# A change to a kernel

A Trainium2 kernel in raw Bass. Each change is traced through the code before it is run; then its result is given, and at the end why.

## The inputs

From the reference program:

~~~python
D_MODEL = 1024
BATCH = 1
SEQ = 512
DEPTH = 2
GRID_W = 64
CTX_LEN = 256
N_MIXERS = 3
DN_ALPHA = (2 * DEPTH) ** 0.25
DN_BETA = (8 * DEPTH) ** -0.25
LN_EPS = 1e-5
RK_HEAD = 64
RK_HEADS = D_MODEL // RK_HEAD
RK_DECAY_LORA = 64
RK_ICLR_LORA = 64
RK_GATE_LORA = 128
RK_DECAY_SCALE = math.exp(-0.5)
RK_GN_EPS = 64e-5
POOL_WINDOWS = (2, 4, 8, 16)
POOL_GROUP = D_MODEL // len(POOL_WINDOWS)
GDN_HEAD = 128
GDN_HEADS = D_MODEL // GDN_HEAD
GDN_CONV = 4
GDN_CHUNK = 64
GDN_NORM_EPS = 1e-6
GDN_IN = 4 * D_MODEL + 4 * GDN_HEADS
D_FF = 2816
N_EXPERTS = 8
TOP_K = 2
D_FF_EXPERT = 1408
N_RWKV_LAYERS = len(range(0, DEPTH, N_MIXERS))
N_POOL_LAYERS = len(range(1, DEPTH, N_MIXERS))
N_GDN_LAYERS = len(range(2, DEPTH, N_MIXERS))
N_DENSE_LAYERS = len(range(0, DEPTH, 2))
N_MOE_LAYERS = len(range(1, DEPTH, 2))
DEPTH_2 = 1
HEAD_DIM = 64
MIX_WIDTH = D_MODEL
WIDTH_A = MIX_WIDTH // 2
WIDTH_B = MIX_WIDTH - WIDTH_A
N_HEADS_A = WIDTH_A // HEAD_DIM
CONV_WIDTH = 3
def setup_inputs(seed=0):
    out = dict(first_inputs(seed))
    for name, value in second_inputs(seed + 1).items():
        if name != "x":
            out[name + "_2"] = value
    return out
def setup_inputs(seed=0):
    import zlib
    import numpy as np
    out = dict(_drawn_inputs(seed))
    spreads = {}
    factors = {'ctx': 5.675,
     'c_ctx': 5.844,
     'rk_w1': 3.408,
     'rk_w2': 3.507,
     'rk_k_k': 6.218,
     'rk_lnx_g': 3.09,
     'rk_lnx_b': 8.0,
     'moe_router_b': 5.662,
     'norm1_g_2': 3.198,
     'q_norm_a_2': 8.0,
     'k_norm_a_2': 8.0,
     'q_norm_b_2': 8.0,
     'k_norm_b_2': 8.0,
     'lambda_q1_2': 3.799,
     'lambda_k1_2': 3.555,
     'lambda_q2_2': 4.277,
     'lambda_k2_2': 3.64,
     'conv_b_2': 5.056}
    for name, (base, spread) in spreads.items():
        noise = np.random.default_rng([zlib.crc32(name.encode()), seed]).standard_normal(out[name].shape)
        drawn = base * np.exp(spread * noise) if base else spread * noise
        out[name] = jnp.asarray(drawn.astype(out[name].dtype))
    for name, factor in factors.items():
        out[name] = (out[name] * factor).astype(out[name].dtype)
    return out
~~~

## The kernel

This version passes the check below. Parts that the changes do not touch are left out, as marked.

~~~python
from contextlib import ExitStack
import numpy as np
from concourse import mybir
from concourse.bass import AP, IndirectOffsetOnAxis, ds
F32 = mybir.dt.float32
I32 = mybir.dt.int32
F32R = mybir.dt.float32r
ALU = mybir.AluOpType
ACT = mybir.ActivationFunctionType
AX = mybir.AxisListType.X
P = 128
D = 1024
KT = D // P
SEQ = 512
# ... lines 15 to 20 left out
NE = 8
FE = 1408
ET = FE // P
TT = SEQ // P
ITEMS = 2 * SEQ // P + NE - 1
# ... lines 26 to 33 left out
GRID_W = 64
CH = 64
# ... lines 36 to 40 left out
PADW = 8
# ... lines 42 to 58 left out
class Marks:
    def __init__(self, sem, names, first=0):
        self.sem, self.names, self.next, self.first = sem, list(names), 0, first
        assert len(set(self.names)) == len(self.names)
    def at(self, name, it=0):
        return it * len(self.names) + self.names.index(name) + (1 + self.first)
    def trips(self, it):
        return it * len(self.names) + self.first
    def begin(self, eng):
        eng.sem_inc(self.sem, self.first)
    def did(self, name):
        assert self.names[self.next % len(self.names)] == name, (name, self.names[self.next % len(self.names)])
        self.next += 1
        return self.sem, 1
class Ring:
    def __init__(self, nc, ctx):
        with nc.sbuf_tensor("w_ring_parts", [P, SLOTS * SLOT], F32R) as self.parts:
# ... lines 76 to 90 left out
    def end(self, n, drains_per_chunk=1):
# ... lines 92 to 95 left out
class Split:
    def __init__(self, nc, ctx, ring, name, width):
        self.nc, self.ring, self.width = nc, ring, width
        hi, lo = (ctx.enter_context(nc.sbuf_tensor(f"sb_{q}_{name}", [P, SLOTS, width], F32R)) for q in ("hi", "lo"))
# ... lines 100 to 127 left out
    def end(self, n):
# ... lines 129 to 131 left out
class Stream:
    EARLY, HALF = 9, FT // 2
    def __init__(self, kernel, ctx, name, up=FT):
        self.nc, self.ring, self.name, self.UP = kernel.nc, kernel.ring, name, up
        self.hi, self.lo = ([ctx.enter_context(self.nc.sbuf_tensor(f"sb_{q}_{name}{i}", [P, 2 * KT * P], F32R)) for i in range(2)]
                            for q in ("hi", "lo"))
        self.w_hi, self.w_lo, self.half, self.x_hi, self.x_lo = (
            kernel.sem(f"{name}_{q}") for q in ("weights_leading", "weights_rest", "half_used", "hidden_leading", "hidden_rest"))
# ... lines 140 to 145 left out
    def leading(self, act, item):
        n, at, width = self.where(item)
        before = item - 2
        if 0 <= before:
            if before >= self.UP and (before - self.UP) % 2 == 0:
                act.wait_ge(self.half, (before - self.UP) // 2 + 1)
# ... lines 152 to 157 left out
        n, at, width = self.where(item)
# ... lines 159 to 161 left out
    def up(self, pe, ps, n, hi, lo, entered=None):
# ... lines 163 to 199 left out
class Entry:
    def __init__(self, kernel, ctx, name, src, own, gamma, beta, layer, scale, shift, SQ, R, H, HH=None, HL=None):
        self.k, self.nc, self.src, self.own, self.SQ, self.R, self.H, self.HH, self.HL = kernel, kernel.nc, src, own, SQ, R, H, HH, HL
        self.gamma, self.beta, self.center = gamma, beta, beta is not None
        self.by, self.plus = (kernel.mod[:, layer, at:at + KT, 0] for at in (scale, shift))
# ... lines 205 to 211 stand in the diff
        self.dve_m = kernel.marks(name + "_dve", (["s01", "s23", "s03"] + [f"c{k}" for k in range(KT)] if center else
                                                  ["q7", "q6", "s67", "q5", "s57"]) + ["by"] + ["scaled"] * center + ["plus", "rec"]
                                  + [x for k in range(KT + 2) for x in [f"n{k}"] * (k < KT) + [f"h{k - 2}"] * (k >= 2 and k % 2 == 0)]
                                   * (HH is not None))
    def pool(self):
        if self.center:
            self.nc.gpsimd.tensor_tensor(self.SQ[:, 2, :], self.src[:, 4, :], self.src[:, 5, :], ALU.add).then_inc(
                *self.pool_m.did("s45"))
    def tensor(self, pe, idle=None):
        ps, src, SQ, mean = self.k.ps, self.src, self.SQ, self.k.con("mean")
        if self.center:
            for x, part in enumerate((src[:, 6, :], src[:, 7, :], SQ[:, 2, :], SQ[:, 0, :])):
                if x == 2:
                    pe.wait_ge(self.pool_m.sem, self.pool_m.at("s45"))
                if x == 3:
                    pe.wait_ge(self.dve_m.sem, self.dve_m.at("s03"))
                last = pe.matmul(ps[:, 6, :], mean, part, start=(x == 0), stop=(x == 3))
# ... lines 229 to 240 stand in the diff
            if self.center:
                act.wait_ge(dve_m.sem, dve_m.at(f"c{k}"))
# ... lines 243 to 249 stand in the diff
        S, dve_m, act_m = self.nc.scalar, self.dve_m, self.act_m
        self.scalar_sums(act, weights)
        for k in range(KT):
            act.wait_ge(dve_m.sem, dve_m.at(f"n{k}"))
            S.activation(self.HH[:, k, :], self.own[:, k, :], ACT.Identity, bias=self.cols[:, 1, k:k + 1],
                         scale=self.cols[:, 0, k:k + 1]).then_inc(self.k.s_hi, 1)
            if k % 2:
                S.activation(self.H[:, k, :], self.own[:, k, :], ACT.Identity, bias=self.cols[:, 1, k:k + 1],
                             scale=self.cols[:, 0, k:k + 1]).then_inc(*act_m.did(f"h{k}"))
        if self.center:
            for k in range(KT):
                S.activation(self.k.X[:, k, :], self.own[:, k, :], ACT.Identity, bias=self.beta[:, k:k + 1],
                             scale=self.gamma[:, k:k + 1]).then_inc(*act_m.did(f"x{k}"))
    def vector_sums(self, dve, weights):
        V, SQ, R, src, own, dve_m, act_m, ps = (self.nc.vector, self.SQ, self.R, self.src, self.own, self.dve_m, self.act_m, self.k.ps)
        if self.center:
            for a, b in ((0, 1), (2, 3)):
                V.tensor_tensor(SQ[:, a // 2, :], src[:, a, :], src[:, b, :], ALU.add).then_inc(*dve_m.did(f"s{a}{b}"))
            dve.wait_ge(dve_m.sem, dve_m.at("s23"))
            V.tensor_tensor(SQ[:, 0, :], SQ[:, 0, :], SQ[:, 1, :], ALU.add).then_inc(*dve_m.did("s03"))
            dve.wait_ge(self.pe_m.sem, self.pe_m.at("mean"))
            for k in range(KT):
                V.tensor_tensor(src[:, k, :], src[:, k, :], ps[:, 6, :], ALU.subtract).then_inc(*dve_m.did(f"c{k}"))
        else:
            for k, total in ((7, None), (6, "s67"), (5, "s57")):
                V.tensor_tensor(SQ[:, k, :], src[:, k, :], src[:, k, :], ALU.mult).then_inc(*dve_m.did(f"q{k}"))
                if total:
                    dve.wait_ge(dve_m.sem, dve_m.at(f"q{k}"))
                    V.tensor_tensor(SQ[:, 7, :], SQ[:, 7, :], SQ[:, k, :], ALU.add).then_inc(*dve_m.did(total))
        V.tensor_tensor(self.cols[:, 0, :], self.gamma, self.by, ALU.mult).then_inc(*dve_m.did("by"))
        if self.center:
            V.tensor_tensor(self.cols[:, 1, :], self.beta, self.by, ALU.mult).then_inc(*dve_m.did("scaled"))
            dve.wait_ge(dve_m.sem, dve_m.at("scaled"))
            V.tensor_tensor(self.cols[:, 1, :], self.cols[:, 1, :], self.plus, ALU.add).then_inc(*dve_m.did("plus"))
        else:
# ... lines 285 to 294 stand in the diff
                dve.wait_ge(act_m.sem, act_m.at(f"h{k}"))
            else:
                dve.wait_ge(self.k.s_hi, self.k.parted + k + 1)
                V.tensor_scalar(self.H[:, k, :], own[:, k, :], self.cols[:, 0, k:k + 1], self.cols[:, 1, k:k + 1], ALU.mult,
                                ALU.add).then_inc(*dve_m.did(f"h{k}"))
                dve.wait_ge(dve_m.sem, dve_m.at(f"h{k}"))
# ... lines 301 to 307 stand in the diff
    def __init__(self, kernel, src, gamma, beta, layer, scale, shift, SQ, R):
        self.k, self.nc, self.src, self.gamma, self.beta, self.SQ, self.R = kernel, kernel.nc, src, gamma, beta, SQ, R
# ... lines 310 to 316 stand in the diff
    def pool(self):
        self.nc.gpsimd.tensor_tensor(self.SQ[:, 2, :], self.src[:, 4, :], self.src[:, 5, :], ALU.add).then_inc(
            *self.pool_m.did("s45"))
    def tensor(self, pe, idle):
        ps, src, SQ, mean = self.k.ps, self.src, self.SQ, self.k.con("mean")
        for x, part in enumerate((src[:, 6, :], src[:, 7, :], SQ[:, 2, :], SQ[:, 0, :])):
            if x == 2:
                pe.wait_ge(self.pool_m.sem, self.pool_m.at("s45"))
            if x == 3:
                pe.wait_ge(self.dve_m.sem, self.dve_m.at("s03"))
            last = pe.matmul(ps[:, 6, :], mean, part, start=(x == 0), stop=(x == 3))
# ... lines 328 to 335 stand in the diff
        for k in range(KT):
            act.wait_ge(dve_m.sem, dve_m.at(f"c{k}"))
# ... lines 338 to 344 stand in the diff
                         scale=self.gamma[:, k:k + 1]).then_inc(*act_m.did(f"x{k}"))
    def vector(self, dve, weights):
        V, src, SQ, R, ps, dve_m, act_m = self.nc.vector, self.src, self.SQ, self.R, self.k.ps, self.dve_m, self.act_m
        for a, b in ((0, 1), (2, 3)):
            V.tensor_tensor(SQ[:, a // 2, :], src[:, a, :], src[:, b, :], ALU.add).then_inc(*dve_m.did(f"s{a}{b}"))
        dve.wait_ge(dve_m.sem, dve_m.at("s23"))
        V.tensor_tensor(SQ[:, 0, :], SQ[:, 0, :], SQ[:, 1, :], ALU.add).then_inc(*dve_m.did("s03"))
        dve.wait_ge(self.pe_m.sem, self.pe_m.at("mean"))
        for k in range(KT):
# ... lines 354 to 363 stand in the diff
            V.tensor_scalar(self.k.H[:, k, :], self.k.X[:, k, :], mod[:, self.layer, self.scale + k, 0:1],
                            mod[:, self.layer, self.shift + k, 0:1], ALU.mult, ALU.add).then_inc(*dve_m.did(f"h{k}"))
def with_next(n, s, trip, c, f):
# ... lines 367 to 382 left out
def project(pe, ring, ps, n, m_tiles, k_tiles, moving, width=BANK, between=None):
# ... lines 384 to 393 left out
class Kernel:
# ... lines 395 to 398 left out
    def sb(self, ctx, name, *shape):
        return ctx.enter_context(self.nc.sbuf_tensor("sb_" + name, [P, *shape], F32))
    def right(self, ctx, name):
        return ctx.enter_context(self.nc.sbuf_tensor("sb_" + name, [P, KT, SEQ], F32, side="right"))
    def before(self, name, *shape):
        with self.nc.sbuf_tensor(f"sb_{name}", [P, *shape], F32) as early:
            pass
        return early
    def shared(self, ctx, name, *shape):
        with self.nc.sbuf_tensor(f"sb_{name}", [P, *shape], F32) as whole:
            pass
        return whole, ctx.enter_context(self.nc.sbuf_tensor(f"sb_{name}_rest", [P, *shape], F32R))
    def marks(self, name, names, first=0):
        return Marks(self.sem(name), names, first)
    def sem(self, name):
        sem = self.nc.alloc_semaphore(name=name)
# ... lines 415 to 423 left out
    def con(self, name, i=0, n=P):
        a = CONST[name][0] + i
        return self.cst[:, a:a + n] if a < KEPT else self.masks[:, a - KEPT:a - KEPT + n]
# ... lines 427 to 432 stand in the diff
            ctx = self.ctx
            self.ring = Ring(nc, ctx)
            self.par = self.sb(ctx, "params", NCOL)
            self.cst = self.sb(ctx, "consts", KEPT)
            self.mod = self.sb(ctx, "mod", 3, 48, 2)
            self.tiny = self.sb(ctx, "tiny", 8)
            self.cs = self.sb(ctx, "c_silu", 3, KT, 2)
            self.ps = ctx.enter_context(nc.psum_tensor("ps", [P, 8, BANK], F32))
# ... lines 441 to 445 left out
            self.X = self.sb(ctx, "x", KT, SEQ)
# ... lines 447 to 460 left out
    def rwkv(self):
        YG = xr = self.B0
        with ExitStack() as mix:
# ... lines 464 to 467 left out
            with ExitStack() as parts:
                XKL, XVL, XVH = (parts.enter_context(self.nc.sbuf_tensor(f"sb_{n}", [P, KT, TOK], F32R)) for n in ("xk_lo", "xv_lo", "xv_hi"))
# ... lines 470 to 475 left out
    def opening(self, h, xx, xk, xv, xr, TW, TA, TG, s_wr, KV1, s_kst, XKL, XVL, XVH):
        nc, A, ring, ps, mod = self.nc, self.A, self.ring, self.ps, self.mod
        S, V, G = nc.scalar, nc.vector, nc.gpsimd
        NR, NADA = KT // 2, 8
        R = SEQ // GRID_W
# ... lines 481 to 485 left out
        dve_m = self.marks("mix_dve", [f"{q}{k}" for q in ("xw", "xa", "xk") for k in range(KT)] + ["xg"]
                           + [f"xv{k}" for k in range(KT)] + ["xr"])
        pe_m = self.marks("mix_pe", [f"{q}{k}" for q in ("w", "a") for k in range(KT)] + ["g"])
        act_m = self.marks("mix_act", ["w", "a", "g"])
# ... lines 490 to 498 left out
        with ExitStack() as st:
            KV0, row = self.sb(st, "kv0", 2, TOK), self.sb(st, "ada_row", 4, BANK)
            KV = (KV0, KV1)
            XKH = st.enter_context(nc.sbuf_tensor("sb_xk_hi", [P, KT, TOK], F32R))
            XH, XL, whole = (XKH, XVH), (XKL, XVL), (xk, xv)
            lw = [b[:, :, :].rearrange("p a n -> p (a n)")[:, 0:KT * P] for b in (KV0, KV1, row)]
            first = [ring.buf[s][:, 0:2048] for s in range(3)]
# ... lines 506 to 513 left out
            with nc.Block() as block:
                @block.sync
                def _(sp):
                    sp.dma_start(self.par[:, :], A["params"]).then_inc(s_par, 16)
                    for c in range(NADA):
                        sp.dma_start(first[c], A["w_ada"][c]).then_inc(s_in[c], 16)
# ... lines 520 to 605 left out
                def _(act):
# ... lines 607 to 626 left out
                    def features(m):
                        for k in range(KT):
                            act.wait_ge(dve_m.sem, dve_m.at(f"x{'kv'[m]}{k}") if m == 0 else dve_m.at("xr"))
                            S.activation(XH[m][:, k, :], whole[m][:, k, :], ACT.Copy).then_inc(s_xh[m], 1)
# ... lines 631 to 778 left out
    def pairs(self, TW, TA, TG, YG, xr, s_wr, s_kst):
        nc, A, ring, ps = self.nc, self.A, self.ring, self.ps
        V, S, G = nc.vector, nc.scalar, nc.gpsimd
        N, QUADS = KT, NCH // 4
# ... lines 783 to 842 left out
        for p in range(N):
            rec = [x for q in range(QUADS) for x in quad(QUADS * p + q)]
# ... lines 845 to 859 left out
            first, turn, stop = 4, ends[0], len(rec) - 16
# ... lines 861 to 898 left out
        with ExitStack() as st:
# ... lines 900 to 931 left out
            with nc.Block() as block:
# ... lines 933 to 967 left out
                def _(pool):
                    def feature(x, p):
# ... lines 970 to 973 left out
                        def own(name):
# ... lines 975 to 1066 left out
                def _(pe):
# ... lines 1068 to 1104 left out
                                pe.wait_ge(o_act.sem, o_act.at("root", p - 2))
# ... lines 1106 to 1110 left out
                            pe.wait_ge(o_act.sem, o_act.at("root", p - 2))
# ... lines 1112 to 1120 left out
                                    pe.wait_ge(f_act.sem, f_act.at("root", p + 2))
# ... lines 1122 to 1126 left out
                    for kind, p, x in plan:
# ... lines 1128 to 1159 left out
                        def at(d):
                            return slice(chunk_at(n, d), chunk_at(n, d) + CH)
# ... lines 1162 to 1167 left out
                                pe.wait_ge(f_pool.sem, f_pool.at("R", p))
# ... lines 1169 to 1182 left out
                        elif head == "trans":
# ... lines 1184 to 1191 left out
                            for d in range(2):
                                first = min(chunk_at(n, d), chunk_at(n + 1, d))
# ... lines 1194 to 1261 left out
                def _(act):
# ... lines 1263 to 1324 left out
                    def output(x, p):
# ... lines 1326 to 1328 left out
                        if x == "root":
                            act.wait_ge(o_pe.sem, o_pe.at("var", p))
# ... lines 1331 to 1383 left out
                def _(dve):
                    def feature(x, p):
                        u = p % 2
                        if x.startswith("scan"):
                            d, c = int(x[4]), int(x[6])
                            lo, hi = SC_CUTS[c]
                            if c == 0:
# ... lines 1391 to 1393 left out
                                if p:
                                    dve.wait_ge(f_pool.sem, f_pool.at("R", p - 1))
# ... lines 1396 to 1398 left out
                        if x.startswith("rec"):
                            lo, hi = REC_CUTS[int(x[3])]
                            dve.wait_ge(f_act.sem, f_act.at("root", p))
# ... lines 1402 to 1410 left out
                    def output(x, p):
                        if x == "yc":
                            dve.wait_ge(o_pe.sem, o_pe.at("mean", p))
                            return V.tensor_tensor(YS[:, 1, :], YS[:, 0, :], ps[:, 6, :], ALU.subtract)
                        lo, hi = OUT_CUTS[int(x[3])]
                        dve.wait_ge(o_act.sem, o_act.at("root", p))
# ... lines 1417 to 1419 left out
                    for kind, p, x in plan:
# ... lines 1421 to 1433 left out
                        if head == "score" and p == 0 and n == 0:
                            dve.wait_ge(s_mask, MASKS * 16)
                            V.tensor_tensor(mL[:, :, :, :].rearrange("p l d n -> p (l d) n"), mL[:, :, :, :].rearrange("p l d n -> p (l d) n"),
                                            id2[:, :].unsqueeze(1).broadcast_to([P, 12, CH]), ALU.add).then_inc(s_diag, 1)
# ... lines 1438 to 1456 left out
                        elif head == "Z":
                            dve.wait_ge(pe_c.sem, pe_c.at(x, p))
                            end = PE2[:, u, 0, chunk_at(n, 0) // CH:chunk_at(n, 0) // CH + 1]
# ... lines 1460 to 1468 left out
    def residual(self, name, src, n, m_tiles, k_tiles, moving, layer, gate, alpha, load_x=None, parts=False):
# ... lines 1470 to 1482 left out
    def residual_block(self, name, src, n, m_tiles, k_tiles, moving, layer, gate, alpha, load_x, split):
        nc, ring, ps, X = self.nc, self.ring, self.ps, self.X
        T = X if alpha is None else self.T
        V = nc.vector
# ... lines 1487 to 1489 left out
        with nc.Block() as block:
            @block.sync
            def _(sp):
                if load_x is not None:
                    sp.dma_start(X[:, :, :], load_x).then_inc(s_x, 16)
# ... lines 1495 to 1511 left out
            def _(act):
                if split:
                    for k in range(k_tiles):
                        nc.scalar.activation(split.x_hi[:, k, :], split.whole[k], ACT.Copy).then_inc(self.s_hi, 1)
# ... lines 1516 to 1519 left out
                if alpha is not None:
                    nc.scalar.activation(T[:, :, :], X[:, :, :], ACT.Copy, scale=alpha).then_inc(s_a, 1)
# ... lines 1522 to 1548 left out
    def norm(self, name, src, gamma, beta, layer, scale, shift):
        with ExitStack() as st:
            SQ, R = self.sb(st, name + "sq", KT, SEQ), self.sb(st, name + "r", SEQ)
            whole = Norm(self, src, gamma, beta, layer, scale, shift, SQ, R)
            with self.nc.Block() as block:
                @block.gpsimd
                def _(pool):
# ... lines 1556 to 1562 stand in the diff
                @block.vector
                def _(dve):
                    whole.vector(dve, lambda: None)
    def rwkv_out(self):
        self.residual("wo", self.A["w_o"], 4, 2, KT, lambda k: self.B0[:, k, :], 0, 16, ALPHA, load_x=self.A["xT"], parts=True)
    def ffn(self):
        nc, A, ring, ps, H, X, mod = self.nc, self.A, self.ring, self.ps, self.H, self.X, self.mod
        S, V = nc.scalar, nc.vector
# ... lines 1571 to 1577 left out
        with ExitStack() as st:
            HID, REST = self.shared(st, "hid", FT, SEQ)
            G, ACC = self.sb(st, "silu", SLOTS, SEQ), self.sb(st, "ada_acc", 2, BANK)
# ... lines 1581 to 1614 left out
            HH, HL = FEAT[:, 0:KT, :], FEAT[:, KT:2 * KT, :]
            NORM = self.before("ffn_squares", KT + 1, SEQ)
            EARLY = st.enter_context(nc.sbuf_tensor("sb_ffn_early", [P, flow.EARLY, SEQ], F32R))
            enter = Entry(self, st, "ln00", self.T, self.T, self.col("lng", 0, 8), self.col("lnb", 0, 8), 0, 32, 24,
# ... lines 1619 to 1623 left out
            def whole(k):
                return HID[:, k, :]
            with nc.Block() as block:
# ... lines 1627 to 1661 left out
                def _(act):
                    enter.scalar(act, lambda: flow.leading(act, 0))
                    for s, trip, c in steps(FT):
# ... lines 1665 to 1667 left out
                        if c == 12:
                            act.wait_ge(enter.act_m.sem, enter.act_m.at(f"x{KT - 1}"))
                            S.activation(X[:, :, :], X[:, :, :], ACT.Copy, scale=ALPHA).then_inc(s_scaled, 1)
# ... lines 1671 to 1680 left out
                def _(dve):
                    enter.vector(dve, lambda: flow.rest(dve, 0))
                    dve.wait_ge(enter.act_m.sem, enter.act_m.at(f"x{KT - 1}"))
                    for s, trip, c in steps(FT):
# ... lines 1685 to 1690 left out
                        V.tensor_tensor(whole(c), G[:, s, :], ps[:, 2 * s + 1, :], ALU.mult).then_inc(ring.drained[s], 1)
# ... lines 1692 to 1718 left out
    def pool(self):
        nc, ring, ps, X, T = self.nc, self.ring, self.ps, self.X, self.T
        V, S = nc.vector, nc.scalar
        R, WIDE = SEQ // GRID_W, GRID_W + 2 * PADW
# ... lines 1723 to 1726 left out
        dve_m = self.marks("pool_dve", [f"n{k}" for k in order] + [x for g in groups for x in
                                                                  [f"s{g}.{i}" for i in range(g + 1)] + [f"mean{g}", f"pooled{g}"]] + ["gps"])
        act_m = self.marks("pool_act", [f"h{k}" for k in order] + [f"x{k}" for k in order])
        Q = self.B0
        with ExitStack() as st:
# ... lines 1732 to 1734 left out
            NORM = self.sb(st, "pool_squares", KT + 1, SEQ)
            enter = Entry(self, st, "ln01", X, X, self.col("lng", 8, 8), self.col("lnb", 8, 8), 1, 8, 0,
# ... lines 1737 to 1739 left out
            with nc.Block() as block:
# ... lines 1741 to 1744 left out
                def _(pool):
                    enter.pool()
# ... lines 1747 to 1749 left out
                def _(act):
                    enter.scalar_sums(act, lambda: None)
                    for k in order:
                        act.wait_ge(dve_m.sem, dve_m.at(f"n{k}"))
                        S.activation(pad[:, k, :, inside], grid(X[:, k, :]), ACT.Identity, bias=enter.cols[:, 1, k:k + 1],
                                     scale=enter.cols[:, 0, k:k + 1]).then_inc(*act_m.did(f"h{k}"))
                    for k in order:
                        S.activation(X[:, k, :], X[:, k, :], ACT.Identity, bias=enter.beta[:, k:k + 1],
                                     scale=enter.gamma[:, k:k + 1]).then_inc(*act_m.did(f"x{k}"))
                    for k in order:
                        act.wait_ge(act_m.sem, act_m.at(f"x{k}"))
# ... lines 1761 to 1767 stand in the diff
                        pe.wait_ge(dve_m.sem, dve_m.at(f"pooled{g}"))
                        for m in range(2):
                            for k in range(2):
# ... lines 1771 to 1774 left out
                @block.vector
                def _(dve):
                    def mine(name):
# ... lines 1778 to 1784 stand in the diff
                        a = pad[:, 2 * g:2 * g + 2, :, :]
                        for i, (lo, back, ahead) in enumerate(((1, 1, 0), (2, 1, 1), (4, 2, 2), (8, 4, 4))[0:g + 1]):
                            b = sums[i % 2]
                            hi = WIDE - ahead - (0, 1, 2, 4)[i]
# ... lines 1789 to 1796 left out
                        for j in range(2):
                            last = V.tensor_tensor(grid(Q[:, 2 * g + j, :]), a[:, j, :, inside],
                                                   self.con("rcnt", g * GRID_W, GRID_W).unsqueeze(1).broadcast_to(
                                                       [P, R, GRID_W]), ALU.mult)
                        last.then_inc(*dve_m.did(f"mean{g}"))
                        mine(f"mean{g}")
# ... lines 1803 to 1824 left out
    def experts(self):
        nc, A, ring, ps, H = self.nc, self.A, self.ring, self.ps, self.H
        HT, EXTRA = self.T, ITEMS - NE
# ... lines 1828 to 1834 left out
        s_exp, s_number, s_lt = self.sem("router_exp"), self.sem("row_numbers"), self.sem("logits_turned")
        V, S = nc.vector, nc.scalar
# ... lines 1837 to 1849 left out
        pe_m = trip_marks("moe_pe", [f"up{c}" for c in range(5)] + ["t0", "up5", "up6", "t1", "up7", "t2", "x0", "x1"]
                          + [f"down{j}" for j in range(DOWN)])
        act_m = trip_marks("moe_act", [f"silu{c}" for c in range(5)] + ["t0", "silu5", "silu6", "t1", "silu7", "t2", "x0", "x1"]
                           + [f"y{j}" for j in range(DOWN)])
        dve_m = trip_marks("moe_dve", [f"hid{c}" for c in range(5)] + ["t0", "hid5", "hid6", "t1", "hid7", "t2", "x0", "x1"])
# ... lines 1855 to 1857 left out
        with ExitStack() as st:
# ... lines 1859 to 1861 left out
            G, HR = self.sb(st, "esilu", 2, HCOL), self.sb(st, "hid_rows", FE)
            YO = self.sb(st, "y_rows_out", D)
            (XH, XL), (HH, HL) = parted("x_feat", KT, P), parted("hid_feat", 12, P)
            with nc.sbuf_tensor("sb_moe_w_first", [P, SLOT], F32):
                SQ = self.before("moe_squares", KT + 1, SEQ)
            WH, WL = parted("moe_w", SLOTS, SLOT)
            whole = Norm(self, self.T, self.col("lng", 16, 8), self.col("lnb", 16, 8), 1, 32, 24, SQ[:, 0:KT, :], SQ[:, KT, :])
            raw = [*ring.buf, *(t[:, :, :].rearrange("p k n -> p (k n)")[:, 0:SLOT] for t in (self.B0, self.H, self.T))]
            L = self.sb(st, "logit", TT, NE)
# ... lines 1871 to 1873 left out
            rank, E, Z, mx, first, second, sel, row, tmp, tmp2, tmp3, tmp4, jump = (
# ... lines 1875 to 1878 left out
            before, steps = G[:, 0, 0:P], self.sb(st, "steps", 4 + ITEMS)
            cnt, nt, start, end, base = (self.sb(st, n, NE) for n in ("rcntx", "rnt", "rstart", "rend", "rbase"))
# ... lines 1881 to 1884 left out
            number = HR[:, EXTRA * NE:EXTRA * NE + P]
# ... lines 1886 to 1889 left out
            with nc.Block() as block:
# ... lines 1891 to 1893 left out
                def _(sp):
# ... lines 1895 to 1904 left out
                    sp.dma_start(rb[:, :], A["router_b"].broadcast_to([P, NE])).then_inc(s_rc, 16)
                    sp.dma_start(low[:, :], A["tie_mask"].broadcast_to([P, NE * NE])).then_inc(s_rc, 16)
                    sp.dma_start(before[:, :], A["before"]).then_inc(s_rc, 16)
                    sp.dma_start(steps[:, :], A["steps"].broadcast_to([P, 4 + ITEMS])).then_inc(s_rc, 16)
# ... lines 1909 to 1932 left out
                def _(pe):
                    def turn_x(half):
                        for k in range(4):
                            at = (4 * half + k) * P
                            last = pe.transpose(ps[:, XB[half], k * P:(k + 1) * P], XI[:, at:at + P], self.con("id"))
                        return last
                    def turn_hidden(b, i):
                        pe.wait_ge(dve_m.sem, dve_m.at(f"hid{min(UP - 1, ((4 * b + 4) * P - 1) // HCOL)}", i))
                        for k in range(4 * b, min(4 * b + 4, ET)):
                            last = pe.transpose(ps[:, HTB[b], (k % 4) * P:(k % 4 + 1) * P], HR[:, k * P:(k + 1) * P],
                                                self.con("id"))
                        last.then_inc(*pe_m.did(f"t{b}"))
                    def three(out, x_hi, x_lo, w_hi, w_lo, first, end):
                        pe.matmul(out, x_lo, w_hi, start=first, stop=False)
                        pe.matmul(out, x_hi, w_lo, start=False, stop=False)
# ... lines 1948 to 1954 stand in the diff
                        last = pe.matmul(ps[0:NE, 4, :], rw[:, k * NE:(k + 1) * NE], H[:, k, :], start=(k == 0), stop=(k == KT - 1))
                    last.then_inc(s_l, 1)
                    for t in range(TT):
                        for g in range(2):
# ... lines 1959 to 1961 left out
                            for k in range(4):
                                last = pe.transpose(ps[:, n % 4, k * P:(k + 1) * P], H[:, 4 * g + k, t * P:(t + 1) * P],
                                                    self.con("id"))
                            last.then_inc(s_tr, 1)
                            if n == 1:
                                pe.wait_ge(route.sem, route.at("flat"))
                                for u in range(TT):
                                    last = pe.matmul(ps[:, 6, u * NE:(u + 1) * NE], flat[0:NE, u * P:(u + 1) * P],
                                                     self.con("id")[0:NE, 0:NE], start=True, stop=True)
                                last.then_inc(s_lt, 1)
                    pe.wait_ge(route.sem, route.at("sel"))
                    for t in range(TT):
                        for u in range(t + 1):
                            last = pe.matmul(ps[:, 7, t * NE:(t + 1) * NE], before[:, :] if u == t else self.con("ones"),
# ... lines 1976 to 2081 left out
                def _(dve):
# ... lines 2083 to 2096 left out
                    def mine(name):
                        dve.wait_ge(route.sem, route.at(name))
                    did = route.did
# ... lines 2100 to 2106 stand in the diff
                    V.tensor_tensor(L[:, :, :], ps[:, 6, 0:TT * NE].rearrange("p (t e) -> p t e", e=NE),
                                    rb[:, :].unsqueeze(1).broadcast_to([P, TT, NE]), ALU.add).then_inc(*did("lg"))
                    mine("lg")
                    other = L[:, :, :].unsqueeze(2).broadcast_to(full)
                    own = L[:, :, :].unsqueeze(3).broadcast_to(full)
                    V.tensor_tensor(cmp[:, :, :, :], other, own, ALU.is_gt).then_inc(*did("gt"))
                    V.tensor_tensor(eq[:, :, :, :], other, own, ALU.is_equal).then_inc(*did("eq"))
                    mine("eq")
                    tie = low[:, :].rearrange("p (a b) -> p a b", b=NE).unsqueeze(1).broadcast_to(full)
# ... lines 2116 to 2121 left out
                    V.tensor_scalar(first[:, :, :], rank[:, :, :], 0.5, None, ALU.is_lt).then_inc(*did("first"))
                    V.tensor_scalar(sel[:, :, :], rank[:, :, :], 1.5, None, ALU.is_lt).then_inc(*did("sel"))
                    mine("sel")
                    V.tensor_tensor(second[:, :, :], sel[:, :, :], first[:, :, :], ALU.subtract).then_inc(*did("second"))
# ... lines 2126 to 2137 left out
                    V.tensor_tensor(c3[:, :, :], cnt[:, :].unsqueeze(2).broadcast_to([P, NE, 3]),
                                    steps[:, 1:4].unsqueeze(1).broadcast_to([P, NE, 3]), ALU.is_gt).then_inc(*did("gtc"))
# ... lines 2140 to 2148 left out
                    V.tensor_tensor(end[:, :], start[:, :], nt[:, :], ALU.add).then_inc(*did("end"))
                    V.tensor_reduce(it[:, ITEMS + 1:ITEMS + 2], nt[:, :], AX, ALU.add).then_inc(*did("total"))
                    mine("total")
                    V.tensor_tensor(ge[:, :, :], steps[:, 4:4 + EXTRA].unsqueeze(2).broadcast_to([P, EXTRA, NE]),
                                    end[:, :].unsqueeze(1).broadcast_to([P, EXTRA, NE]), ALU.is_ge).then_inc(*did("ge"))
# ... lines 2154 to 2175 left out
                    V.tensor_tensor(tmp3[:, :, :], row[:, :, :], first[:, :, :], ALU.mult).then_inc(*did("ra0"))
# ... lines 2177 to 2191 left out
                    V.reciprocal(mx[:, :, 1:2], mx[:, :, 1:2]).then_inc(*did("rec"))
                    mine("rec")
                    V.tensor_tensor(E[:, :, :], E[:, :, :], mx[:, :, 1:2].broadcast_to([P, TT, NE]), ALU.mult).then_inc(*did("gate"))
                    mine("gate")
                    V.tensor_tensor(tmp[:, :, :], E[:, :, :], first[:, :, :], ALU.mult).then_inc(*did("ga0"))
# ... lines 2197 to 2247 left out
    def collect(self):
        nc, A, ps, T, X = self.nc, self.A, self.ps, self.T, self.X
        V, S = nc.vector, nc.scalar
# ... lines 2251 to 2253 left out
        dve_m = self.marks("collect_dve", [f"{q}{t}" for t in range(TT) for q in ("a", "b")])
        with nc.Block() as block:
# ... lines 2256 to 2263 left out
            def _(act):
                S.activation(T[:, :, :], X[:, :, :], ACT.Copy, scale=ALPHA).then_inc(s_t, 1)
# ... lines 2266 to 2293 left out
    def attention(self):
        nc, A, ring, ps, X, T, H, mod = self.nc, self.A, self.ring, self.ps, self.X, self.T, self.H, self.mod
        V, S = nc.vector, nc.scalar
        with ExitStack() as st:
            NORM = self.before("qkv_squares", KT + 1, SEQ)
# ... lines 2299 to 2309 left out
    def qkv(self, QK, VV, lam, NORM, s_g):
        nc, A, ring, ps, H = self.nc, self.A, self.ring, self.ps, self.H
        V, S = nc.vector, nc.scalar
        NV = 4
        s_vo, s_sq, s_sum, s_root, s_rec = (self.sem(f"qkv_{q}") for q in ("vout", "sq", "sums", "root", "rec"))
        s_sel, s_sp, s_nn = self.sem("head_sums_in"), self.sem("qk_spread"), self.sem("qk_normed")
        lam_d, lam_p, lam_a = self.marks("lam_dve", ["prod", "sub", "lam"]), self.sem("lam_pe"), self.sem("lam_act")
# ... lines 2317 to 2320 left out
        with nc.sbuf_tensor("sb_qkv_hh", [P, KT, SEQ], F32R, side="right") as HH:
            with nc.sbuf_tensor("sb_qkv_hl", [P, KT, SEQ], F32R, side="right") as HL:
                pass
        self.T, self.B0 = self.right(self.t, "t_more"), self.right(self.b, "b0_more")
        with ExitStack() as st:
            SQ, R = H, self.sb(st, "qk_r", SEQ)
# ... lines 2327 to 2329 left out
            enter = Entry(self, st, "rms1", self.X, H, self.col("n1g", 0, 8), None, 2, 8, 0, NORM[:, 0:KT, :], NORM[:, KT, :], H, HH, HL)
            with nc.Block() as block:
# ... lines 2332 to 2352 left out
                def _(pe):
# ... lines 2354 to 2366 left out
                    def squares(lo, hi):
# ... lines 2368 to 2480 left out
    def heads(self, QK, VV, lam, O, s_g):
        nc, ps = self.nc, self.ps
        V, S, G = nc.vector, nc.scalar, nc.gpsimd
# ... lines 2484 to 2507 left out
        pe_m, act_m, dve_m = self.marks("at_pe", pe_names), self.marks("at_act", act_names), self.marks("at_dve", dve_names)
        pool_m = self.marks("at_pool", ["q0.1", "q0.0"] + pool_names)
        with ExitStack() as st:
# ... lines 2511 to 2517 left out
            PR, ON, R = self.sb(st, "pr", 6, SEQ), self.sb(st, "on", 2, SEQ), self.sb(st, "on_r", SEQ)
# ... lines 2519 to 2691 left out
    def convffn(self):
        nc, A, ring, ps, X, H, mod = self.nc, self.A, self.ring, self.ps, self.X, self.H, self.mod
        V, S = nc.vector, nc.scalar
# ... lines 2695 to 2699 left out
        with ExitStack() as st:
# ... lines 2701 to 2704 left out
            HH = st.enter_context(nc.sbuf_tensor("sb_conv_hh", [P, KT, SEQ], F32R))
            NORM = self.before("conv_squares", KT + 1, SEQ)
            EARLY = st.enter_context(nc.sbuf_tensor("sb_conv_early", [P, flow.EARLY, SEQ], F32R))
            self.h.close()
            HL = self.h.enter_context(nc.sbuf_tensor("sb_conv_hl", [P, KT, SEQ], F32R, side="right"))
            enter = Entry(self, st, "rms2", X, H, self.col("n2g", 0, 8), None, 2, 32, 24, NORM[:, 0:KT, :], NORM[:, KT, :], H, HH, HL)
# ... lines 2711 to 2718 left out
            def whole(k):
# ... lines 2720 to 2929 left out
def kernel(**inputs):
# ... lines 2931 to 2942 left out
~~~

## The check

Each version is built for the chip and then run in the instruction-level simulator with its race detector on. The run must end, and the outputs must be finite and agree with the reference within bounds. A version can fail by a data race, a semaphore race, a deadlock, NaN or inf, wrong values, a read of memory that it has not written, or a refusal by the build. The simulator fills memory that was never written with NaN and refuses most reads of bytes that still belong to an earlier tile.

## Change 1, to the kernel above

~~~diff
--- before.py
+++ after.py
@@ -205,7 +205,7 @@
         self.cols = kernel.sb(ctx, name + "_cols", 2, KT)
         self.squares = range(KT if self.center else 5)
         center = self.center
-        self.pe_m = kernel.marks(name + "_pe", ["mean"] * center + ["var"])
+        self.pe_m = kernel.marks(name + "_pe", ["mean"] * center + ["var", "wide"])
         self.pool_m = kernel.marks(name + "_pool", ["s45"] * center)
         self.act_m = kernel.marks(name + "_act", [f"q{k}" for k in self.squares] + ["root"] + [f"h{k}" for k in range(1, KT, 2)] * (HH is not None)
                                   + [f"x{k}" for k in range(KT)] * (center and HH is not None))
@@ -229,12 +229,16 @@
             last.then_inc(*self.pe_m.did("mean"))
         for k in self.squares:
             pe.wait_ge(self.act_m.sem, self.act_m.at(f"q{k}"))
-            last = pe.matmul(ps[:, 7, :], mean, SQ[:, k, :], start=(k == 0), stop=(k == KT - 1))
+            last = self.k.token_sums(pe, SQ[:, k, :], k == 0, k == KT - 1)
         if not self.center:
             pe.wait_ge(self.dve_m.sem, self.dve_m.at("s57"))
-            last = pe.matmul(ps[:, 7, :], mean, SQ[:, 7, :], start=False, stop=True)
+            last = self.k.token_sums(pe, SQ[:, 7, :], False, True)
         last.then_inc(*self.pe_m.did("var"))
-        self.k.keep_warm(pe, *(idle or (5, 7 if self.center else 9)))
+        bank, products = idle or (5, 5)
+        self.k.keep_warm(pe, bank, 2)
+        pe.wait_ge(self.dve_m.sem, self.dve_m.at("rec"))
+        self.k.token_spread(pe, self.R).then_inc(*self.pe_m.did("wide"))
+        self.k.keep_warm(pe, bank, products)
     def scalar_sums(self, act, weights):
         S, dve_m, act_m = self.nc.scalar, self.dve_m, self.act_m
         for k in self.squares:
@@ -243,7 +247,7 @@
             S.activation(self.SQ[:, k, :], self.src[:, k, :], ACT.Square).then_inc(*act_m.did(f"q{k}"))
         weights()
         act.wait_ge(self.pe_m.sem, self.pe_m.at("var"))
-        S.activation(self.R[:, :], self.k.ps[:, 7, :], ACT.Sqrt,
+        S.activation(self.R[:, 0:TT], self.k.token_means(), ACT.Sqrt,
                      bias=self.k.tiny[:, 0:1] if self.center else self.k.tiny[:, 2:3]).then_inc(*act_m.did("root"))
         act.wait_ge(dve_m.sem, dve_m.at("plus"))
     def scalar(self, act, weights):
@@ -285,10 +289,10 @@
             V.tensor_copy(self.cols[:, 1, :], self.plus).then_inc(*dve_m.did("plus"))
         weights()
         dve.wait_ge(act_m.sem, act_m.at("root"))
-        V.reciprocal(R[:, :], R[:, :]).then_inc(*dve_m.did("rec"))
-        dve.wait_ge(dve_m.sem, dve_m.at("rec"))
+        V.reciprocal(R[:, 0:TT], R[:, 0:TT]).then_inc(*dve_m.did("rec"))
+        dve.wait_ge(self.pe_m.sem, self.pe_m.at("wide"))
     def vector(self, dve, weights):
-        V, R, src, own, dve_m, act_m = self.nc.vector, self.R, self.src, self.own, self.dve_m, self.act_m
+        V, src, own, dve_m, act_m = self.nc.vector, self.src, self.own, self.dve_m, self.act_m
         self.vector_sums(dve, weights)
         def whole(k):
             if k % 2:
@@ -301,7 +305,7 @@
             V.tensor_tensor(self.HL[:, k, :], self.H[:, k, :], self.HH[:, k, :].bitcast(F32), ALU.subtract).then_inc(self.k.s_lo, 1)
         for k in range(KT + 2):
             if k < KT:
-                V.tensor_tensor(own[:, k, :], src[:, k, :], R[:, :], ALU.mult).then_inc(*dve_m.did(f"n{k}"))
+                V.tensor_tensor(own[:, k, :], src[:, k, :], self.k.ps[:, 6, :], ALU.mult).then_inc(*dve_m.did(f"n{k}"))
             if k >= 2:
                 whole(k - 2)
 class Norm:
@@ -310,7 +314,7 @@
         self.layer, self.scale, self.shift = layer, scale, shift
         tiles = range(KT)
         self.pe_m, self.act_m, self.dve_m, self.pool_m = (Marks(sem, names, at) for sem, names, at in zip(kernel.norm_sems, (
-            ["mean", "var"], [f"q{k}" for k in tiles] + ["root"] + [f"x{k}" for k in tiles],
+            ["mean", "var", "wide"], [f"q{k}" for k in tiles] + ["root"] + [f"x{k}" for k in tiles],
             ["s01", "s23", "s03"] + [f"c{k}" for k in tiles] + ["rec"] + [f"n{k}" for k in tiles] + [f"h{k}" for k in tiles],
             ["s45"]), kernel.normed))
         kernel.normed = [at + len(m.names) for at, m in zip(kernel.normed, (self.pe_m, self.act_m, self.dve_m, self.pool_m))]
@@ -328,8 +332,11 @@
         last.then_inc(*self.pe_m.did("mean"))
         for k in range(KT):
             pe.wait_ge(self.act_m.sem, self.act_m.at(f"q{k}"))
-            last = pe.matmul(ps[:, 7, :], mean, SQ[:, k, :], start=(k == 0), stop=(k == KT - 1))
+            last = self.k.token_sums(pe, SQ[:, k, :], k == 0, k == KT - 1)
         last.then_inc(*self.pe_m.did("var"))
+        self.k.keep_warm(pe, 5, 2)
+        pe.wait_ge(self.dve_m.sem, self.dve_m.at("rec"))
+        self.k.token_spread(pe, self.R).then_inc(*self.pe_m.did("wide"))
         self.k.keep_warm(pe, 5, idle)
     def scalar(self, act, weights):
         S, src, dve_m, act_m = self.nc.scalar, self.src, self.dve_m, self.act_m
@@ -338,7 +345,7 @@
             S.activation(self.SQ[:, k, :], src[:, k, :], ACT.Square).then_inc(*act_m.did(f"q{k}"))
         weights()
         act.wait_ge(self.pe_m.sem, self.pe_m.at("var"))
-        S.activation(self.R[:, :], self.k.ps[:, 7, :], ACT.Sqrt, bias=self.k.tiny[:, 0:1]).then_inc(*act_m.did("root"))
+        S.activation(self.R[:, 0:TT], self.k.token_means(), ACT.Sqrt, bias=self.k.tiny[:, 0:1]).then_inc(*act_m.did("root"))
         for k in range(KT):
             act.wait_ge(dve_m.sem, dve_m.at(f"n{k}"))
             S.activation(self.k.X[:, k, :], src[:, k, :], ACT.Identity, bias=self.beta[:, k:k + 1],
@@ -354,10 +361,10 @@
             V.tensor_tensor(src[:, k, :], src[:, k, :], ps[:, 6, :], ALU.subtract).then_inc(*dve_m.did(f"c{k}"))
         weights()
         dve.wait_ge(act_m.sem, act_m.at("root"))
-        V.reciprocal(R[:, :], R[:, :]).then_inc(*dve_m.did("rec"))
-        dve.wait_ge(dve_m.sem, dve_m.at("rec"))
+        V.reciprocal(R[:, 0:TT], R[:, 0:TT]).then_inc(*dve_m.did("rec"))
+        dve.wait_ge(self.pe_m.sem, self.pe_m.at("wide"))
         for k in range(KT):
-            V.tensor_tensor(src[:, k, :], src[:, k, :], R[:, :], ALU.mult).then_inc(*dve_m.did(f"n{k}"))
+            V.tensor_tensor(src[:, k, :], src[:, k, :], ps[:, 6, :], ALU.mult).then_inc(*dve_m.did(f"n{k}"))
         mod = self.k.mod
         for k in range(KT):
             dve.wait_ge(act_m.sem, act_m.at(f"x{k}"))
@@ -427,6 +434,17 @@
     def keep_warm(self, pe, bank, products):
         for _ in range(products):
             pe.matmul(self.ps[:, bank, :], self.con("ones"), self.cst[:, 0:BANK], start=True, stop=True)
+    def token_sums(self, pe, squares, first, end):
+        for t in range(TT):
+            last = pe.matmul(self.ps[:, 7, 2 * t:2 * t + 2], squares[:, t * P:(t + 1) * P], self.con("mean", 0, 2),
+                             start=first and t == 0, stop=end and t == TT - 1)
+        return last
+    def token_means(self):
+        return self.ps[:, 7, 0:2 * TT].rearrange("p (t n) -> p t n", n=2)[:, :, 0]
+    def token_spread(self, pe, column):
+        for t in range(TT):
+            last = pe.matmul(self.ps[:, 6, t * P:(t + 1) * P], column[:, t:t + 1].broadcast_to([P, P]), self.con("id"), start=True, stop=True)
+        return last
     def build(self):
         nc = self.nc
         with self.ctx:
@@ -1556,7 +1574,7 @@
                     whole.pool()
                 @block.tensor
                 def _(pe):
-                    whole.tensor(pe, 14)
+                    whole.tensor(pe, 10)
                 @block.scalar
                 def _(act):
                     whole.scalar(act, lambda: None)
@@ -1761,7 +1779,7 @@
                         S.activation(T[:, k, :], X[:, k, :], ACT.Copy, scale=ALPHA).then_inc(s_a, 1)
                 @block.tensor
                 def _(pe):
-                    enter.tensor(pe, (0, 18))
+                    enter.tensor(pe, (0, 14))
                     pe.wait_ge(s_w, 16)
                     pe.wait_ge(act_m.sem, act_m.at(f"h{order[0]}"))
                     for g in groups:
@@ -1778,7 +1796,7 @@
                         dve.wait_ge(dve_m.sem, dve_m.at(name))
                     enter.vector_sums(dve, lambda: None)
                     for k in order:
-                        V.tensor_tensor(X[:, k, :], X[:, k, :], enter.R[:, :], ALU.mult).then_inc(*dve_m.did(f"n{k}"))
+                        V.tensor_tensor(X[:, k, :], X[:, k, :], ps[:, 6, :], ALU.mult).then_inc(*dve_m.did(f"n{k}"))
                     dve.wait_ge(s_zero, 2)
                     for g in groups:
                         dve.wait_ge(act_m.sem, act_m.at(f"h{2 * g + 1}"))
@@ -1948,7 +1966,7 @@
                         return pe.matmul(out, x_hi, w_hi, start=False, stop=end)
                     whole.tensor(pe, 2)
                     pe.wait_ge(s_rc, 80)
-                    pe.matmul(ps[:, 6, 0:P], self.con("ones"), before[:, :], start=True, stop=True).then_inc(s_number, 1)
+                    pe.matmul(ps[:, 7, 0:P], self.con("ones"), before[:, :], start=True, stop=True).then_inc(s_number, 1)
                     self.keep_warm(pe, 5, 3)
                     for k in range(KT):
                         pe.wait_ge(whole.dve_m.sem, whole.dve_m.at(f"h{k}"))
@@ -2100,7 +2118,7 @@
                     full = [P, TT, NE, NE]
                     whole.vector(dve, lambda: rest(0, 0))
                     dve.wait_ge(s_number, 1)
-                    V.tensor_copy(number, ps[:, 6, 0:P]).then_inc(*did("number"))
+                    V.tensor_copy(number, ps[:, 7, 0:P]).then_inc(*did("number"))
                     dve.wait_ge(s_l, 1)
                     V.tensor_copy(flat[0:NE, :], ps[0:NE, 4, :]).then_inc(*did("flat"))
                     dve.wait_ge(s_lt, 1)
~~~

### Trace

1. The hunks in order.
- `Entry.pe_m` gains "wide".
- `Entry.tensor`: the variance product goes through `token_sums` into bank 7, columns 0 to 7. It then warms, waits for "rec", spreads R into bank 6 by `token_spread`, and warms again.
- `scalar_sums`: Sqrt reads `token_means()` (bank 7) and writes `R[:, 0:TT]`.
- `vector_sums`: the reciprocal covers `R[:, 0:TT]`, then waits for "wide".
- `Entry.vector`: n{k} multiplies by bank 6.
- `Norm` gets the same edits; `keep_warm` counts change (14 to 10, 18 to 14).
- `Kernel` gains three helpers.
- `pool` multiplies X by bank 6.
- `experts`: the row number product and its copy move from bank 6 to bank 7.

2. Do the shapes of `token_sums` give the variance? TT = 512/128 = 4. At t=0 the stationary operand is `squares[:, 0:128]` (128 features by 128 tokens) and the moving one is `con("mean", 0, 2)`, [128, 2]. The output is `ps[:, 7, 0:2]`, tokens on partitions; t=3 writes columns 6:8. The old product gave `out[m, n]` as the sum over the features of `mean[k, m] * SQ[k, n]`, and used it as a row equal on all partitions, so every column of mean is the same weight. Two of its columns give the same number per token, twice. The value is right.

3. Do the accumulation bits hold with four groups in one bank? k=0, t=0 has `start=True`. The Trainium skill's PSUM page says this clears the bits of the whole 2 KiB bank on the quadrants written; M = 128, so all four. k=0, t=1..3 have start False and meet clear bits in columns 2:8, so they overwrite. k=1 and later add to set bits. No later start occurs in the bank, because the test is `first and t == 0`. The page names this as a working idiom for disjoint columns. Without centering, k runs 0..4 with `k == KT - 1` never true, then `SQ[:, 7, :]` closes with (False, True); the sum of squares 5, 6 and 7 is awaited by "s57". This is closed by the flags.

4. Read back: `ps[:, 7, 0:8]` becomes [P, 4, 2], and index 0 gives [P, 4] at step 2. All four elements are written before "var", which is attached to the last product; matmuls complete in program order. ACT writes `R[:, 0:4]`, and DVE inverts the same four after "root". Nothing reads columns 4:512 of R: the three former readers (Entry, Norm, pool) all changed to bank 6.

5. `token_spread`: the stationary operand is `column[:, t:t+1].broadcast_to([P, P])`, r[token] along a zero free step, with partitions from dim 0. The moving operand is id. `out[m, n]` = sum of `r[k] * id[k, n]` = r[n], on each partition m. t=3 fills columns 384:512, so all 512 are written. Each has start=True; clearing bits leaves the data of earlier columns alone and nothing accumulates. R comes from F32 tiles (`before`, `sb`), and id is already used with `self.con("id")` in experts, so both operands are fp32. In the n{k} product only one input is in PSUM, which VectorE allows.

6. Is bank 6 free when the spread writes it? With centering it held the mean, read by c0..c7 on DVE. PE waits for "rec", which is counted on the same semaphore after every c mark. For Norm the marks are 3 + 8, then rec = 12 plus the base, so reaching it needs all eight c increments. ACT's read of bank 7 also precedes, since DVE waits for "root" before rec. No overlap remains.

7. Could the added PE wait close a cycle? PE: var, warm, wait rec. DVE: `weights()`, wait root, rec. ACT: `weights()`, wait var, root. Then PE spreads and increments "wide", and DVE goes on. ACT's `plus` comes from DVE before `weights()`. For `Stream.leading` at item 0, before = -2, so no wait on PE. In experts, what PE formerly issued early (number, warming) is awaited by DVE only after `whole.vector`. The lambda bodies for the experts and qkv are partly left out; nothing printed makes them wait for later PE work.

8. Mark counts: `did` asserts the order. PE issues mean, var, wide in both classes, each once; Entry without centering issues var, wide. `kernel.normed` advances by `len(m.names)`, so the second Norm starts three later, matching its increments. The `idle` unpacking fits (0, 14) and the default (5, 5); `Norm` still takes a number.

9. Who writes bank 6 after the spread while n{k} still reads it? In experts the number product used bank 6 right after `whole.tensor`, with only s_rc as its wait; it would have met the reads, and it is now in bank 7. Bank 7's last reader, root, finished before rec, which PE has waited for. The copy reads bank 7 and increments "number", ahead of "sel", for which PE waits before the next bank 7 product. The `lt` products in bank 6 wait for "flat", later than all n on DVE. Closed by the move itself.

10. In pool the warming goes to bank 0, and group products wait for `pooled{g}`, after all n on DVE. In ffn the printed drain reads `ps[:, 2 * s + 1, :]`; whether a slot reaches bank 6 rests on lines left out, but a finished chunk needs all eight HH tiles, and HH 7 waits for n7. For qkv and convffn bank 6 is newly used by the entry; their other products there, the lambda one among them, are left out.

11. R may lie under later tiles (`ffn_squares` under EARLY, `moe_squares` under the split weights). Its last reader is now PE's spread. DVE waits for "wide" before n0, and ACT waits for n{k}, so later ACT and DVE writers are ordered after PE's read. That is no weaker than before.

12. No fault was found. The riskiest access is the long-lived read of bank 6 by n{k}, closed in experts by the move to bank 7 and elsewhere by waits behind the last n. The left-out uses of bank 6 in qkv and convffn remain the main doubt. The forecast is a pass.

Verdict before the run: it passes the check (chance of passing: 83 in 100).

### Result

The version passed the check.

## Why change 1 passed

A near version failed with a data race:

~~~text
PsumBankConflict: PSUM bank conflict (core 0): DVE READ(ps) and the earlier PE WRITE(ps) both use PSUM bank 6, partitions 0-31, and nothing orders them: the earlier instruction is PE instruction #10871 and engine DVE is only synchronized with PE instructions through #10868.
Prior Instruction I-21407 :  PE Matmult wait:S[router_in]>=80 out=[dt.float32@ps_set+3072:[[4096, 128], [1, 128]]] in=[dt.float32@sb_esilu_set:[[352, 128], [1, 128]], dt.float32@sb_consts_set+512:[[896, 128], [1, 128]]] start_tensor_calc=True stop_tensor_calc=True tile_size=(128, 128) tile_position=(0, 0)  update:S[row_numbers]++1
[cut]
~~~

From that version to this one:

~~~diff
--- before.py
+++ after.py
@@ -1967,5 +1967,5 @@
                     whole.tensor(pe, 2)
                     pe.wait_ge(s_rc, 80)
-                    pe.matmul(ps[:, 6, 0:P], self.con("ones"), before[:, :], start=True, stop=True).then_inc(s_number, 1)
+                    pe.matmul(ps[:, 7, 0:P], self.con("ones"), before[:, :], start=True, stop=True).then_inc(s_number, 1)
                     self.keep_warm(pe, 5, 3)
                     for k in range(KT):
@@ -2119,5 +2119,5 @@
                     whole.vector(dve, lambda: rest(0, 0))
                     dve.wait_ge(s_number, 1)
-                    V.tensor_copy(number, ps[:, 6, 0:P]).then_inc(*did("number"))
+                    V.tensor_copy(number, ps[:, 7, 0:P]).then_inc(*did("number"))
                     dve.wait_ge(s_l, 1)
                     V.tensor_copy(flat[0:NE, :], ps[0:NE, 4, :]).then_inc(*did("flat"))
~~~

The easiest place to break was the new long life of bank 6. Change 1 makes `V.tensor_tensor(src[:, k, :], src[:, k, :], ps[:, 6, :], ALU.mult)` read it for all eight n marks, after the "wide" wait. In experts, PE goes on past "wide" to two warming products and the row-number product, whose only printed wait is `pe.wait_ge(s_rc, 80)`. That wait concerns input loads, not DVE.

The near version left this product in bank 6. The message names its write at `ps_set+3072`, which is 6 × 512, as PE #10871, and says DVE is synchronized only through #10868. The two numbers between fit `whole.tensor(pe, 2)`, so #10868 is likely the last spread product. The DVE reader is cut off, and is likely an n multiply.

Here product and copy use `ps[:, 7, 0:P]`. Bank 7's earlier reader, the Sqrt, finished before "rec", for which PE has waited; DVE waits for `s_number` before the copy. The deciding rule is the message's: two engines on one bank need an order. The Trainium skill's PSUM page likewise says that TensorE writing and VectorE reading one bank and quadrant together raises `PSUM_COLLISION`. The chip itself: not run.

The trace in hindsight. The forecast was right. Step 9 decided it: it names the row-number product, says that `s_rc` was its only wait and that "it would have met the reads", and closes it by the move to bank 7. The near version's message confirms that account.



Step 10 rested on left-out lines for ffn, qkv and convffn, and steps 7 and 11 partly did, through the `weights()` bodies and the writers over R. The pass settles these doubts for the simulator only. It also settles there that the zero-step stationary operand of `token_spread` and the four groups in bank 7 are accepted and give right values.

To carry over. When a change makes VectorE read a PSUM bank for longer, look at each later TensorE write to that bank and find a wait on the last read or on a later VectorE instruction, or a barrier, between the two; a wait on input loads, like the one on `s_rc` here, does not order it.
